# A change to a kernel

A Trainium2 kernel in Tile for eight cores. Each change is traced through the code before it is run; then its result is given, and at the end why.

## The inputs

From the reference program:

~~~python
D_MODEL = 1024
BATCH = 1
SEQ = 2048
DEPTH = 1
N_MIXERS = 4
N_HEADS = 16
HEAD_DIM = D_MODEL // N_HEADS
D_FF = ((8 * D_MODEL // 3 + 127) // 128) * 128
SHORT_CONV_K = 3
CONFORMER_K = 31
FFN_CONV_K = 3
FOX_Q_BLOCK = 128
MOBA_BLOCK = 256
MOBA_TOPK = 3
MOBA_Q_CHUNK = 64
ALIBI_MAX_EXP = 8.0
RMS_EPS = 1e-6
LN_EPS = 1e-5
NEG_INF = -1e30
kernel_name = 'hybrid_interleaved_conv_fox_moba_block'
_drawn_inputs = setup_float32
def setup_float32(seed: int = 0) -> dict:
    key = jax.random.key(0)
    ks = iter(jax.random.split(key, 40))
    f32 = jnp.float32
    D = D_MODEL
    def w(shape, fan_in, mult=1.0):
        return jax.random.normal(next(ks), shape, f32) * (mult * fan_in ** -0.5)
    def gain(shape):
        return 1.0 + 0.02 * jax.random.normal(next(ks), shape, f32)
    def bias(shape):
        return 0.02 * jax.random.normal(next(ks), shape, f32)
    n_a, n_b, n_c, n_d = [len(range(m, DEPTH, N_MIXERS)) for m in range(N_MIXERS)]
    return {
        'x': jax.random.normal(next(ks), (BATCH, SEQ, D), f32),
        'c': jax.random.normal(next(ks), (BATCH, D), f32),
        'ln_mix_g': gain((DEPTH, D)),
        'ln_ffn_g': gain((DEPTH, D)),
        'ada_w': w((DEPTH, D, 6 * D), D, 0.5),
        'ada_b': bias((DEPTH, 6 * D)),
        'ffn_up': w((DEPTH, D, 2 * D_FF), D),
        'ffn_conv': w((DEPTH, FFN_CONV_K, D_FF), FFN_CONV_K),
        'ffn_down': w((DEPTH, D_FF, D), D_FF),
        'sc_in': w((n_a, D, 3 * D), D),
        'sc_conv': w((n_a, SHORT_CONV_K, D), SHORT_CONV_K),
        'sc_out': w((n_a, D, D), D),
        'cf_in': w((n_b, D, 2 * D), D),
        'cf_dw': w((n_b, CONFORMER_K, D), CONFORMER_K),
        'cf_dw_b': bias((n_b, D)),
        'cf_ln_g': gain((n_b, D)),
        'cf_ln_b': bias((n_b, D)),
        'cf_out': w((n_b, D, D), D),
        'fox_in': w((n_c, D, 3 * D + N_HEADS), D),
        'fox_bf': jax.random.uniform(next(ks), (n_c, N_HEADS), f32, 1.0, 4.0),
        'fox_qn': gain((n_c, HEAD_DIM)),
        'fox_kn': gain((n_c, HEAD_DIM)),
        'fox_out': w((n_c, D, D), D),
        'moba_in': w((n_d, D, 3 * D), D),
        'moba_qn': gain((n_d, HEAD_DIM)),
        'moba_kn': gain((n_d, HEAD_DIM)),
        'moba_out': w((n_d, D, D), D),
    }
def setup_float32(seed=0):
    import zlib
    import numpy as np
    out = dict(_drawn_inputs(seed))
    spreads = {}
    factors = {'ln_mix_g': 4.511, 'ln_ffn_g': 39.138}
    for name, (base, spread) in spreads.items():
        noise = np.random.default_rng([zlib.crc32(name.encode()), seed]).standard_normal(out[name].shape)
        drawn = base * np.exp(spread * noise) if base else spread * noise
        out[name] = jnp.asarray(drawn.astype(out[name].dtype))
    for name, factor in factors.items():
        out[name] = (out[name] * factor).astype(out[name].dtype)
    return out
def setup_inputs():
    return {k: jnp.asarray(v).astype(jnp.bfloat16) for k, v in setup_float32(0).items()}
~~~

## The kernel

This version passes the check below.

~~~python
import concourse.bass as bass
import concourse.tile as tile
from concourse import mybir
from concourse.libnrt import PhysicalAddress
from concourse.masks import make_identity
from concourse.replica_groups import get_dma_mask_from_physical, logical_to_physical_core_id
BF = mybir.dt.bfloat16
F32 = mybir.dt.float32
ACT = mybir.ActivationFunctionType
ALU = mybir.AluOpType
D = 1024
DFF = 2816
NJ = DFF // 128
RMS_EPS = 1e-6
GROUPS = [list(range(8))]
PIECES = ((0, 0, 512), (0, 512, 512), (1, 0, 256), (1, 256, 256), (1, 512, 256), (1, 768, 128), (1, 896, 128))
def input_shard_spec():
    return {}
def kernel(tc, ins, outs):
    nc = tc.nc
    x = ins["x"][0]
    out = outs[0][0]
    with (
        tc.sbuf_pool(name="cst", bufs=1) as cst,
        tc.sbuf_pool(name="wk", bufs=1) as wk,
        tc.sbuf_pool(name="tmp", bufs=3) as tmp,
        tc.sbuf_pool(name="wpool", bufs=1) as wp,
        tc.psum_pool(name="psum", bufs=8) as pp,
        tc.manual_schedule(engines={mybir.EngineType.PE, mybir.EngineType.SP}),
    ):
        def psum(dt=F32):
            return pp.tile([128, 512 if dt == F32 else 1024], dt, name="ps", tag="ps")
        def after(load, inst):
            tc.add_manual_dep(
                load.ins, inst.ins.name,
                mybir.DependencyInfo(mybir.DependencyClass.Sync, mybir.DependencyReason.DATA),
                reason="leave the DMA engines to the exchange",
            )
        def to_all(cc, sem, dst, src):
            for arm in tc.SwitchCoreId([mybir.EngineType.Pool], n=128):
                rank = arm.logical % 8
                me = logical_to_physical_core_id(arm.logical)
                peers = [logical_to_physical_core_id(arm.logical - rank + r) for r in range(8)]
                masks = [get_dma_mask_from_physical(me, p) if p != me else 0xFFFF for p in peers]
                free, engines = set(range(16)), {}
                for p, m in sorted(zip(peers, masks), key=lambda pm: bin(pm[1]).count("1")):
                    pick = sorted(e for e in free if m >> e & 1)[:2]
                    free -= set(pick)
                    engines[p] = sum(1 << e for e in pick)
                send = []
                for p in peers:
                    to = PhysicalAddress.from_phys(p)
                    send.append(
                        bass.RemoteDMATransfer(
                            dma_engine_mask=engines[p], src=src,
                            dst=bass.Dst(dst(rank), rid=to.rid, pnc=to.pnc, write_sem=sem.sem),
                        )
                    )
                cc.remote_dma_fused(send)
        c_sb = cst.tile([128, 8], BF, name="c_sb")
        ada1 = cst.tile([128, 8, 256], BF, name="ada1")
        xin = [wk.tile([128, D], BF, name=f"x{t}", tag="e2k", bufs=6) for t in range(2)]
        xh = wk.tile([4, D], BF, name="xh", tag="e2k", bufs=6)
        rows = cst.tile([106, 128], BF, name="rows")
        b1 = cst.tile([1, 256], BF, name="b1")
        b2 = cst.tile([4, 128], BF, name="b2")
        ada_w = ins["ada_w"][0].rearrange("(p j) n -> p j n", j=8)
        for arm in tc.SwitchCoreId([mybir.EngineType.SP], n=128):
            rank = arm.logical % 8
            r0, c0 = rank * 256, rank * 256
            def load_ada(j):
                nc.sync.dma_start(out=ada1[:, j : j + 4, :], in_=ada_w[:, j : j + 4, c0 : c0 + 256])
            nc.sync.dma_start(out=xin[0][:], in_=x[r0 : r0 + 128, :])
            nc.sync.dma_start(out=c_sb[:], in_=ins["c"][0].rearrange("(p j) -> p j", j=8))
            load_ada(0)
            h0 = (r0 + 2044) % 2048
            nc.sync.dma_start(out=xh[:], in_=x[h0 : h0 + 4, :])
            load_ada(4)
            nc.sync.dma_start(out=b1[:], in_=ins["ada_b"][:, c0 : c0 + 256])
            nc.sync.dma_start(out=xin[1][:], in_=x[r0 + 128 : r0 + 256, :])
        pid_sp = nc.sync.partition_id()
        pid = nc.vector.partition_id()
        sc_in = ins["sc_in"][0].rearrange("(k p) n -> p k n", p=128)
        off = {"b": 0, "c": D, "x": 2 * D}
        win = {}
        def load_in(typ, half, q=None, ks=(0, 8)):
            if (typ, half) not in win:
                win[typ, half] = wp.tile([128, 8, 512], BF, name="wbig", tag="wbig", bufs=6)
            o, n = (0, 512) if q is None else (q * 256, 256)
            c0 = off[typ] + half * 512 + o
            k0, k1 = ks
            return nc.sync.dma_start(
                out=win[typ, half][:, k0:k1, o : o + n], in_=sc_in[:, k0:k1, c0 : c0 + n]
            )
        load_in("c", 0, 0)
        nc.sync.dma_start(out=rows[24:32], in_=ins["ln_mix_g"][0].rearrange("(k p) -> k p", p=128))
        nc.sync.dma_start(out=rows[32:40], in_=ins["ln_ffn_g"][0].rearrange("(k p) -> k p", p=128))
        nc.sync.dma_start(out=rows[0:24], in_=ins["sc_conv"][0].rearrange("t (k p) -> (t k) p", p=128))
        nc.sync.dma_start(out=rows[40:106], in_=ins["ffn_conv"][0].rearrange("t (k p) -> (t k) p", p=128))
        nc.sync.dma_start(
            out=b2[:],
            in_=ins["ada_b"][0][bass.ds(pid_sp * 512 + 2048, 512)].rearrange("(r c) -> r c", c=128),
        )
        m1 = cst.tile([8, 256], F32, name="m1")
        m2 = cst.tile([32, 128], BF, name="m2")
        xT = wk.tile([128, 8, 272], BF, name="xT")[:, :, 12:272]
        hT = wk.tile([128, 8, 272], BF, name="hT")[:, :, 12:272]
        with tc.collective(replica_groups=GROUPS, shared_outs=[m1[:], m2[:]], sems=2) as cc:
            with tc.manual_schedule(
                engines={mybir.EngineType.DVE, mybir.EngineType.Activation, mybir.EngineType.Pool}
            ):
                warm = cst.tile([128, 512], BF, name="warm")
                nc.vector.memset(warm[:], 0.0)
                ident = cst.tile([128, 128], BF, name="ident")
                make_identity(nc, ident[:])
                identf = cst.tile([128, 128], F32, name="identf")
                ones = cst.tile([128, 128], BF, name="ones")
                nc.vector.memset(ones[:], 1.0 / D)
                mhalf = cst.tile([128, 4], F32, name="mhalf")
                nc.vector.memset(mhalf[:], -0.5)
                maskt = cst.tile([128, 8], F32, name="maskt")
                nc.vector.memset(maskt[:], 1.0)
                nc.vector.memset(maskt[:, 0:1], 0.0)
                mask = cst.tile([128, 1], F32, name="mask")
                nc.vector.tensor_copy(identf[:], ident[:])
                nc.vector.tensor_copy(mask[:], maskt[:, bass.ds(pid, 1)])
                cs = cst.tile([128, 8], BF, name="cs")
                nc.scalar.activation(cs[:], warm[:, 0:8], ACT.Silu)
                nc.scalar.activation(cs[:], c_sb[:], ACT.Silu)
                ps_w, ps_m1 = psum(), psum()
                def keep_warm(n):
                    for _ in range(n):
                        nc.tensor.matmul(
                            ps_w[:, 0:256], lhsT=warm[:, 0:128], rhs=warm[:, 0:256], start=True, stop=True
                        )
                def squares(t):
                    n = 512 if t == 0 else 768
                    junk = tmp.tile([128, 768], BF, name="junk", tag="f4")
                    junk2 = tmp.tile([128, 512], BF, name="junk2", tag="ta")
                    ma = wk.tile([128, 1], F32, name=f"ma{t}")
                    mb = wk.tile([128, 1], F32, name=f"mb{t}")
                    nc.scalar.activation(junk[:, 0:n], xin[t][:, 0:n], ACT.Square, scale=1.0 / 32.0, accum_out=ma[:])
                    nc.vector.scalar_tensor_tensor(
                        junk2[:, 0 : 1024 - n], xin[t][:, n:1024], 1.0 / D, xin[t][:, n:1024], ALU.mult, ALU.mult,
                        accum_out=mb[:],
                    )
                    return ma, mb
                def rstd_of(t, ma, mb):
                    ms = wk.tile([128, 1], F32, name=f"ms{t}")
                    nc.vector.scalar_tensor_tensor(ms[:], ma[:], RMS_EPS, mb[:], ALU.add, ALU.add)
                    r = wk.tile([128, 1], F32, name=f"rs{t}")
                    nc.gpsimd.tensor_tensor(r[:], ms[:], mhalf[:, 0:1], ALU.pow)
                    return r
                def scale_x(t, r):
                    xx = wk.tile([128, D], BF, name=f"xx{t}", tag="e2k", bufs=6)
                    nc.vector.tensor_scalar(xx[:, 0:768], xin[t][:, 0:768], r[:], None, ALU.mult)
                    nc.scalar.activation(xx[:, 768:1024], xin[t][:, 768:1024], ACT.Copy, scale=r[:])
                    return xx
                def raw(t, ps, ks=range(8)):
                    for k in ks:
                        nc.tensor.transpose(
                            ps[:, k * 128 : k * 128 + 128], xin[t][:, k * 128 : (k + 1) * 128], ident[:]
                        )
                def raw_out(t, ps):
                    nc.scalar.activation(
                        xT[:, :, 4 + t * 128 : 132 + t * 128], ps[:].rearrange("p (k t) -> p k t", k=8), ACT.Copy
                    )
                def normed(t, xx, ks=range(8)):
                    for k in ks:
                        nc.tensor.transpose(
                            ps_n[k // 4][:, (k % 4) * 256 + t * 128 : (k % 4) * 256 + t * 128 + 128],
                            xx[:, k * 128 : (k + 1) * 128], ident[:],
                        )
                def mod_row(js):
                    for j in js:
                        nc.tensor.matmul(
                            ps_m1[0:1, 0:256], lhsT=cs[:, j : j + 1], rhs=ada1[:, j, :], start=j == 0, stop=j == 7
                        )
                keep_warm(11)
                misc, ps_c1 = psum(), psum()
                ps_x0 = psum(BF)
                raw(0, ps_x0, range(7))
                for k in range(8):
                    nc.tensor.matmul(
                        misc[:, k * 4 : k * 4 + 4], lhsT=xh[:, k * 128 : (k + 1) * 128], rhs=ident[0:4, 0:4],
                        start=True, stop=True,
                    )
                xhT = misc[:, 0:32].rearrange("p (k t) -> p k t", k=8)
                ma0, mb0 = squares(0)
                sqh = wk.tile([128, 8, 4], BF, name="sqh")
                nc.scalar.activation(sqh[:], xhT, ACT.Square)
                r0 = rstd_of(0, ma0, mb0)
                mod_row(range(8))
                xx0 = scale_x(0, r0)
                m1s = cst.tile([1, 256], F32, name="m1s")
                m1_ready = nc.vector.tensor_tensor(m1s[:], ps_m1[0:1, 0:256], b1[:], ALU.add)
                nc.tensor.matmul(
                    ps_c1[:, 32:64], lhsT=ones[:], rhs=sqh[:].rearrange("p k t -> p (k t)"), start=True, stop=True
                )
                raw(0, ps_x0, (7,))
                ps_n = [psum(BF) for _ in range(2)]
                normed(0, xx0)
                ps_x1 = psum(BF)
                raw(1, ps_x1)
                keep_warm(9)
                ma1, mb1 = squares(1)
                to_all(cc, cc.sems[0], lambda r: m1[r : r + 1, :], m1s[:])
                cc.wait_inc(cc.sems[0], 16, acquire=[m1[:]])
                raw_out(0, ps_x0)
                r1 = rstd_of(1, ma1, mb1)
                nc.vector.tensor_copy(xT[:, :, 0:4], xhT)
                mh = wk.tile([128, 4], F32, name="mh")
                nc.vector.tensor_reduce(
                    mh[:], ps_c1[:, 32:64].rearrange("p (k t) -> p t k", k=8), mybir.AxisListType.X, ALU.add
                )
                mhe = wk.tile([128, 4], F32, name="mhe")
                nc.vector.tensor_scalar(mhe[:], mh[:], RMS_EPS, None, ALU.add)
                rh = wk.tile([128, 4], F32, name="rh")
                nc.gpsimd.tensor_tensor(rh[:], mhe[:], mhalf[:], ALU.pow)
                xx1 = scale_x(1, r1)
                xhn = wk.tile([128, 8, 4], F32, name="xhn")
                nc.tensor.matmul(misc[:, 64:170], lhsT=rows[:], rhs=ident[0:106, 0:106], start=True, stop=True)
                cols = cst.tile([128, 106], F32, name="cols")
                nc.vector.tensor_copy(cols[:], misc[:, 64:170])
                nc.vector.tensor_tensor(
                    xhn[:], xT[:, :, 0:4], rh[:].unsqueeze(1).to_broadcast([128, 8, 4]), ALU.mult
                )
                normed(1, xx1, (0, 4))
                for h in range(2):
                    nc.tensor.transpose(ps_c1[:, h * 8 : h * 8 + 8], m1[0:8, h * 128 : h * 128 + 128], identf[0:8, 0:8])
                normed(1, xx1, (1, 5, 2, 6, 3, 7))
                keep_warm(6)
                mod1 = ps_c1[:, 0:16].rearrange("p (h r) -> p h r", h=2)
                gs1 = cst.tile([128, 8], F32, name="gs1")
                sh1 = cst.tile([128, 8], F32, name="sh1")
                nc.vector.scalar_tensor_tensor(
                    gs1[:].rearrange("p (r h) -> p h r", h=2), mod1[:, :, 4:8], 1.0,
                    cols[:, 24:32].rearrange("p (r h) -> p h r", h=2), ALU.add, ALU.mult,
                )
                nc.vector.tensor_copy(sh1[:].rearrange("p (r h) -> p h r", h=2), mod1[:, :, 0:4])
                hh = wk.tile([128, 8, 4], F32, name="hh")
                nc.vector.scalar_tensor_tensor(
                    hh[:], xhn[:], mask[:], gs1[:].unsqueeze(2).to_broadcast([128, 8, 4]), ALU.mult, ALU.mult
                )
                K_FIRST = (0, 4, 1, 5, 2, 6, 3, 7)
                for k in K_FIRST:
                    if k == 1:
                        nc.vector.scalar_tensor_tensor(
                            hT[:, :, 0:4], sh1[:].unsqueeze(2).to_broadcast([128, 8, 4]), mask[:], hh[:], ALU.mult, ALU.add
                        )
                    src = ps_n[k // 4][:, (k % 4) * 256 : (k % 4) * 256 + 256]
                    if k >= 4:
                        nc.vector.tensor_scalar(
                            hT[:, k, 4:260], src, gs1[:, k : k + 1], sh1[:, k : k + 1], ALU.mult, ALU.add
                        )
                    else:
                        nc.scalar.activation(
                            hT[:, k, 4:260], src, ACT.Identity, bias=sh1[:, k : k + 1], scale=gs1[:, k : k + 1]
                        )
                raw_out(1, ps_x1)
                ones1 = cst.tile([128, 128], F32, name="ones1")
                nc.vector.memset(ones1[:], 1.0)
            after(load_in("x", 0, 0), m1_ready)
            load_in("c", 0, 1)
            load_in("x", 0, 1)
            ada2 = wp.tile([128, 8, 512], BF, name="ada2", tag="L8", bufs=4, padded_shape=[128, 8, 528])
            for q in range(2):
                load_in("c", 1, q)
                load_in("x", 1, q)
            nc.sync.dma_start(
                out=ada2[:],
                in_=ada_w[:, :, bass.ds(pid_sp * 512 + 2048, 512)],
            )
            load_in("b", 0)
            load_in("b", 1)
            def mm_in(ps, typ, j, k, a=0, b=260):
                nc.tensor.matmul(
                    ps[:, 0 : b - a], lhsT=win[typ, j // 4][:, k, (j % 4) * 128 : (j % 4) * 128 + 128],
                    rhs=hT[:, k, a:b], start=k == 0, stop=k == 7,
                )
            cv = wp.tile([128, 8, 264], F32, name="cv", tag="L8", bufs=4)[:, :, 0:258]
            def conv_mix(j, pc, px):
                cx = tmp.tile([128, 260], BF, name="cx")
                nc.scalar.activation(cx[:], pc[:, 0:260], ACT.Copy)
                p = tmp.tile([128, 260], F32, name="p", tag="ta")
                nc.vector.tensor_tensor(p[:], px[:, 0:260], cx[:], ALU.mult)
                t1 = tmp.tile([128, 258], F32, name="t1", tag="tb")
                nc.scalar.activation(t1[:], p[:, 2:260], ACT.Copy, scale=cols[:, 16 + j : 17 + j])
                t2 = tmp.tile([128, 258], F32, name="t2", tag="tc")
                nc.vector.scalar_tensor_tensor(t2[:], p[:, 1:259], cols[:, 8 + j : 9 + j], t1[:], ALU.mult, ALU.add)
                nc.vector.scalar_tensor_tensor(cv[:, j, :], p[:, 0:258], cols[:, j : j + 1], t2[:], ALU.mult, ALU.add)
            grp = {(typ, j): psum() for typ in ("c", "x") for j in (0, 1)}
            for typ in ("c", "x"):
                for k in K_FIRST:
                    for j in (0, 1):
                        mm_in(grp[typ, j], typ, j, k)
            for j in (0, 1):
                conv_mix(j, grp["c", j], grp["x", j])
            for j in range(2, 8):
                pc, px = psum(), psum()
                for k in range(8):
                    mm_in(pc, "c", j, k)
                if j == 6:
                    ps_m2 = psum()
                    for b in range(4):
                        for i in range(8):
                            nc.tensor.matmul(
                                ps_m2[:, b : b + 1], lhsT=ada2[:, i, b * 128 : b * 128 + 128], rhs=cs[:, i : i + 1],
                                start=i == 0, stop=i == 7,
                            )
                    m2c = cst.tile([128, 4], BF, name="m2c")
                    nc.vector.tensor_copy(m2c[:], ps_m2[:, 0:4])
                for k in range(8):
                    mm_in(px, "x", j, k)
                conv_mix(j, pc, px)
                if j == 7:
                    ps_t2 = psum(BF)
                    nc.tensor.transpose(ps_t2[0:4, 0:128], m2c[:], ident[:])
                    m2s = cst.tile([4, 128], BF, name="m2s")
                    m2_ready = nc.vector.tensor_tensor(m2s[:], ps_t2[0:4, 0:128], b2[:], ALU.add)
                    to_all(cc, cc.sems[1], lambda r: m2[4 * r : 4 * r + 4, :], m2s[:])
                    cc.wait_inc(cc.sems[1], 16, acquire=[m2[:]])
                    wout = []
                    sc_out = ins["sc_out"][0].rearrange("(k p) n -> p k n", p=128)
                    for half in range(2):
                        w = wp.tile([128, 8, 512], BF, name=f"wout{half}", tag="L8", bufs=4)
                        for o in (0, 256):
                            c0 = half * 512 + o
                            ld = nc.sync.dma_start(out=w[:, :, o : o + 256], in_=sc_out[:, :, c0 : c0 + 256])
                            if c0 == 0:
                                after(ld, m2_ready)
                        wout.append(w)
                    up = ins["ffn_up"][0].rearrange("(k p) n -> p k n", p=128)
                    down = ins["ffn_down"][0].rearrange("(k p) n -> p k n", p=128)
                    wu = {}
                    wd = []
                    for q in range(NJ // 2):
                        for typ, o in (("u", 0), ("g", DFF)):
                            w = wp.tile([128, 8, 256], BF, name="wup", tag="wup", bufs=11)
                            nc.sync.dma_start(out=w[:], in_=up[:, :, o + q * 256 : o + q * 256 + 256])
                            wu[typ, q] = w
                        for i in {4: (0,), 5: (1,), 6: (2,), 7: (3,), 10: (4, 5)}.get(q, ()):
                            n = min(4, NJ - 4 * i)
                            w = wp.tile([128, 4, D], BF, name="wbig", tag="wbig", bufs=6)
                            nc.sync.dma_start(out=w[:, :n], in_=down[:, 4 * i : 4 * i + n, :])
                            wd.append(w)
        gat = wk.tile([128, 8, 272], BF, name="gat")[:, :, 14:272]
        spans = ((0, 130), (130, 258))
        def b_block(h, j):
            a, b = spans[h]
            pb = psum()
            for k in range(8):
                mm_in(pb, "b", j, k, a + 2, b + 2)
            nc.vector.tensor_tensor(gat[:, j, a:b], pb[:, 0 : b - a], cv[:, j, a:b], ALU.mult)
        for j in range(8):
            b_block(0, j)
        for j in range(2):
            b_block(1, j)
        ps_c2 = psum(BF)
        nc.tensor.transpose(ps_c2[:, 0:32], m2[:], ident[0:32, 0:32])
        mod2 = cst.tile([128, 32], F32, name="mod2")
        nc.vector.tensor_copy(mod2[:], ps_c2[:, 0:32])
        gs2 = cst.tile([128, 8], F32, name="gs2")
        nc.vector.scalar_tensor_tensor(gs2[:], mod2[:, 16:24], 1.0, cols[:, 32:40], ALU.add, ALU.mult)
        sh2 = mod2[:, 8:16]
        row2 = nc.dram_tensor("row2", [8, 128], BF)
        nc.gpsimd.dma_start(out=row2[:], in_=m2[24:32, :])
        gt2 = wk.tile([128, D], BF, name="gt2", tag="e2k", bufs=6)
        nc.gpsimd.dma_start(out=gt2[:], in_=row2[:].rearrange("r c -> (r c)").unsqueeze(0).to_broadcast([128, D]))
        gt1 = mod2[:, 0:8]
        x1T = wk.tile([128, 8, 272], BF, name="x1T")[:, :, 14:272]
        h2T = wk.tile([128, 8, 272], BF, name="h2T")[:, :, 14:272]
        def out_proj(h, j):
            a, b = spans[h]
            py = psum()
            for k in range(8):
                nc.tensor.matmul(
                    py[:, 0 : b - a], lhsT=wout[j // 4][:, k, (j % 4) * 128 : (j % 4) * 128 + 128],
                    rhs=gat[:, k, a:b], start=k == 0, stop=k == 7,
                )
            nc.vector.scalar_tensor_tensor(
                x1T[:, j, a:b], py[:, 0 : b - a], gt1[:, j : j + 1], xT[:, j, 2 + a : 2 + b], ALU.mult, ALU.add
            )
            sq = tmp.tile([128, 130], BF, name="sq", bufs=10)
            nc.scalar.activation(sq[:, 0 : b - a], x1T[:, j, a:b], ACT.Square)
            return sq
        sh2m = cst.tile([128, 8], F32, name="sh2m")
        nc.vector.tensor_scalar(sh2m[:], sh2, mask[:], None, ALU.mult)
        def ssq(h, sqs):
            s0 = 2 if h == 0 else 0
            ps = psum()
            for j in range(8):
                nc.tensor.matmul(ps[:, 0:1], lhsT=sqs[j][:, s0 : s0 + 128], rhs=ones[:, 0:1], start=j == 0, stop=j == 7)
            for j in range(8 if h == 0 else 0):
                nc.tensor.matmul(ps[:, 1:3], lhsT=ones[:], rhs=sqs[j][:, 0:2], start=j == 0, stop=j == 7)
            n = 3 if h == 0 else 1
            ms = wk.tile([128, 4], F32, name=f"n_ms{h}")
            r = wk.tile([128, 4], F32, name=f"n_r{h}")
            nc.vector.tensor_scalar(ms[:, :n], ps[:, :n], RMS_EPS, None, ALU.add)
            nc.gpsimd.tensor_tensor(r[:, 0:1], ms[:, 0:1], mhalf[:, 0:1], ALU.pow)
            diag = wk.tile([128, 128], F32, name=f"diag{h}")
            nc.vector.tensor_scalar(diag[:], identf[:], r[:, 0:1], None, ALU.mult)
            if h == 0:
                rb = wk.tile([128, 2], F32, name="rb")
                nc.gpsimd.tensor_tensor(rb[:], ms[:, 1:3], mhalf[:, 0:2], ALU.pow)
                return diag, rb
            return diag
        def spread(diag, h):
            ps = psum()
            nc.tensor.matmul(ps[:, 0:128], lhsT=ones1[:], rhs=diag[:], start=True, stop=True)
            bs = wk.tile([128, 128], F32, name=f"bs{h}")
            nc.scalar.activation(bs[:], ps[:, 0:128], ACT.Copy)
            return ps, bs
        def before(r):
            u = wk.tile([128, 8, 2], F32, name="u")
            nc.vector.tensor_tensor(
                u[:], x1T[:, :, 0:2], r[:].unsqueeze(1).to_broadcast([128, 8, 2]), ALU.mult
            )
            v = wk.tile([128, 8, 2], F32, name="v")
            nc.vector.scalar_tensor_tensor(
                v[:], u[:], mask[:], gs2[:].unsqueeze(2).to_broadcast([128, 8, 2]), ALU.mult, ALU.mult
            )
            nc.vector.tensor_tensor(
                h2T[:, :, 0:2], v[:], sh2m[:].unsqueeze(2).to_broadcast([128, 8, 2]), ALU.add
            )
        def modulate(h, k, bc):
            a, b = (2, 130) if h == 0 else spans[1]
            t = tmp.tile([128, 128], F32, name="hn", bufs=4)
            if k in ((5, 7) if h == 0 else (1, 3, 5, 7)):
                nc.gpsimd.tensor_tensor(t[:], x1T[:, k, a:b], bc[1][:], ALU.mult)
                if h == 0:
                    nc.scalar.activation(
                        h2T[:, k, a:b], t[:], ACT.Identity, bias=sh2[:, k : k + 1], scale=gs2[:, k : k + 1]
                    )
                else:
                    nc.gpsimd.tensor_scalar(
                        h2T[:, k, a:b], t[:], gs2[:, k : k + 1], sh2[:, k : k + 1], ALU.mult, ALU.add
                    )
            else:
                nc.vector.scalar_tensor_tensor(
                    t[:], x1T[:, k, a:b], gs2[:, k : k + 1], bc[0][:, 0:128], ALU.mult, ALU.mult
                )
                nc.scalar.activation(h2T[:, k, a:b], t[:], ACT.Identity, bias=sh2[:, k : k + 1])
        x1n = [wk.tile([128, D], BF, name=f"x1n{t}", tag="e2k", bufs=6) for t in range(2)]
        def x1_nat(t):
            ps = psum(BF)
            for k in range(8):
                nc.tensor.transpose(ps[:, k * 128 : k * 128 + 128], x1T[:, k, 2 + t * 128 : 130 + t * 128], ident[:])
            nc.scalar.activation(x1n[t][:], ps[:], ACT.Copy)
        act = [wk.tile([128, 256], BF, name=f"act{j}") for j in range(NJ)]
        def mm_u(pu, j, k, a, n):
            q, o = j // 2, (j % 2) * 128
            nc.tensor.matmul(
                pu[:, 0 : n + 2], lhsT=wu["u", q][:, k, o : o + 128], rhs=h2T[:, k, a : a + n + 2],
                start=k == 0, stop=k == 7,
            )
        def mm_g(pg, j, k, a, n):
            q, o = j // 2, (j % 2) * 128
            nc.tensor.matmul(
                pg[:, 0:n], lhsT=wu["g", q][:, k, o : o + 128], rhs=h2T[:, k, a + 2 : a + n + 2],
                start=k == 0, stop=k == 7,
            )
        def glu(j, a, n, pu, pg):
            w = [cols[:, 40 + 22 * i + j : 41 + 22 * i + j] for i in range(3)]
            t1 = tmp.tile([128, 256], F32, name="f1", tag="ta")
            nc.scalar.activation(t1[:, :n], pu[:, 2 : n + 2], ACT.Copy, scale=w[2])
            t2 = tmp.tile([128, 256], F32, name="f2", tag="tb")
            nc.vector.scalar_tensor_tensor(t2[:, :n], pu[:, 1 : n + 1], w[1], t1[:, :n], ALU.mult, ALU.add)
            t3 = tmp.tile([128, 256], F32, name="f3", tag="tc")
            nc.vector.scalar_tensor_tensor(t3[:, :n], pu[:, 0:n], w[0], t2[:, :n], ALU.mult, ALU.add)
            s = tmp.tile([128, 256], F32, name="f4", tag="f4")
            nc.scalar.activation(s[:, :n], t3[:, :n], ACT.Silu)
            nc.vector.tensor_tensor(act[j][:, a : a + n], pg[:, 0:n], s[:, :n], ALU.mult)
        def ffn(j, a, n):
            pu, pg = psum(), psum()
            for k in range(8):
                mm_u(pu, j, k, a, n)
            for k in range(8):
                mm_g(pg, j, k, a, n)
            glu(j, a, n, pu, pg)
        def ffn_pair(j0, a, n, aside=None):
            ps = [(psum(), psum()) for _ in range(2)]
            for k in range(8):
                if aside and k == 6:
                    aside()
                for i in range(2):
                    mm_u(ps[i][0], j0 + i, k, a, n)
                    mm_g(ps[i][1], j0 + i, k, a, n)
            for i in range(2):
                glu(j0 + i, a, n, *ps[i])
        SPLIT = 8
        sqa = [out_proj(0, j) for j in range(8)]
        for j in range(2, 4):
            b_block(1, j)
        diag_a, rb = ssq(0, sqa)
        for j in range(4, 8):
            b_block(1, j)
        bc_a = spread(diag_a, 0)
        before(rb)
        sqb = []
        for j in range(8):
            sqb.append(out_proj(1, j))
            modulate(0, j, bc_a)
        half_b = []
        def ssq_b():
            with tc.high_priority():
                half_b.append(ssq(1, sqb))
        ffn_pair(0, 0, 128, ssq_b)
        ffn(2, 0, 128)
        with tc.high_priority():
            bc_b = spread(half_b[0], 1)
        for j in range(3, SPLIT):
            ffn(j, 0, 128)
            for k in {3: (1, 3, 5, 7, 0, 2), 4: (4, 6)}.get(j, ()):
                modulate(1, k, bc_b)
        for j in range(2):
            ffn(j, 128, 128)
        for j in range(2, SPLIT):
            ffn(j, 128, 128)
        for j in range(SPLIT, NJ):
            ffn(j, 0, 256)
            if j - SPLIT in (2, 4):
                x1_nat((j - SPLIT) // 2 - 1)
        res = wk.tile([128, 2, D], BF, name="res")
        land = [wp.tile([128, 7 * 512], BF, name=f"land{b}", tag="L8", bufs=4) for b in range(4)]
        with tc.collective(replica_groups=GROUPS, shared_outs=[b[:] for b in land], sems=len(PIECES)) as cc:
            last = PIECES[-1]
            tail = [wp.tile([128, 16, 128], BF, name="wup", tag="wup", bufs=11) for _ in range(2)]
            for i, w in enumerate(wd):
                n = min(4, NJ - 4 * i)
                nc.gpsimd.tensor_tensor(
                    tail[i // 4][:, (i % 4) * 4 : (i % 4) * 4 + n, :], w[:, 0:n, 896:1024],
                    gt2[:, 896:1024].unsqueeze(1).to_broadcast([128, n, 128]), ALU.mult,
                )
            for t, c0, n in PIECES:
                ps = psum()
                if (t, c0, n) == last:
                    nc.tensor.matmul(ps[:, :n], lhsT=x1T[:, 7, 130:258], rhs=ident[:], start=True, stop=False)
                    for j in range(NJ):
                        nc.tensor.matmul(
                            ps[:, :n], lhsT=act[j][:, 128:256], rhs=tail[j // 16][:, j % 16, :],
                            start=False, stop=j == NJ - 1,
                        )
                    nc.vector.tensor_copy(res[:, t, c0 : c0 + n], ps[:, :n])
                    continue
                for j in range(NJ):
                    nc.tensor.matmul(
                        ps[:, :n], lhsT=act[j][:, t * 128 : t * 128 + 128],
                        rhs=wd[j // 4][:, j % 4, c0 : c0 + n], start=j == 0, stop=j == NJ - 1,
                    )
                for i in range(0, n, 256):
                    m, c = min(n, 256), c0 + i
                    o = tmp.tile([128, 256], F32, name="o", tag="ta")
                    nc.vector.tensor_tensor(
                        o[:, :m], ps[:, i : i + m], gt2[:, c : c + m], ALU.mult
                    )
                    nc.vector.tensor_tensor(res[:, t, c : c + m], o[:, :m], x1n[t][:, c : c + m], ALU.add)
            def landing(i):
                t, c0, n = PIECES[i]
                if n == 128:
                    return whole(t, 768, 256)[:, :, c0 - 768 : c0 - 640]
                return whole(t, c0, n)
            def whole(t, c0, n):
                at = 7 * (c0 % 512)
                return land[2 * t + c0 // 512][:, at : at + 7 * n].rearrange("p (r n) -> p r n", r=7)
            out_r = out.rearrange("(r t p) f -> t p r f", t=2, p=128)
            for arm in tc.SwitchCoreId([mybir.EngineType.Pool, mybir.EngineType.SP, mybir.EngineType.Activation], n=128):
                rank = arm.logical % 8
                root = logical_to_physical_core_id(arm.logical - rank)
                if rank == 0:
                    cc.wait_entry_barrier(synchronizes=[b[:] for b in land])
                    total = sum(
                        bin(get_dma_mask_from_physical(logical_to_physical_core_id(arm.logical + r), root)).count("1")
                        for r in range(1, 8)
                    )
                    for i in range(len(PIECES)):
                        cc.wait_inc(cc.sems[i], total, acquire=[landing(i)])
                    for t, c0, n in PIECES[:-2] + ((1, 768, 256),):
                        nc.scalar.dma_start(out=out_r[t][:, 0, c0 : c0 + n], in_=res[:, t, c0 : c0 + n])
                        nc.sync.dma_start(out=out_r[t][:, 1:8, c0 : c0 + n], in_=whole(t, c0, n))
                else:
                    me = logical_to_physical_core_id(arm.logical)
                    to = PhysicalAddress.from_phys(root)
                    for i, (t, c0, n) in enumerate(PIECES):
                        cc.remote_dma(
                            landing(i)[:, rank - 1, :], res[:, t, c0 : c0 + n], remote_sem=cc.sems[i],
                            pid=to.pnc, routing_id=to.rid, dma_engine_mask=get_dma_mask_from_physical(me, root),
                        )
~~~

## The check

Each version is built for the chip and then run in the instruction-level simulator with its race detector on. The run must end, and the outputs must be finite and agree with the reference within bounds. A version can fail by a data race, a semaphore race, a deadlock, NaN or inf, wrong values, a read of memory that it has not written, or a refusal by the build. The simulator fills memory that was never written with NaN and refuses most reads of bytes that still belong to an earlier tile. Tile gives a tile its slot at its first write; tiles of one tag take their slots in the order in which the code first writes them, while other ready work may be reordered; a deadlock over slots is found when the kernel is built.

## Change 1, to the kernel above

~~~diff
--- before.py
+++ after.py
@@ -222,13 +222,15 @@
                 nc.tensor.matmul(misc[:, 64:170], lhsT=rows[:], rhs=ident[0:106, 0:106], start=True, stop=True)
                 cols = cst.tile([128, 106], F32, name="cols")
                 nc.vector.tensor_copy(cols[:], misc[:, 64:170])
-                nc.vector.tensor_tensor(
-                    xhn[:], xT[:, :, 0:4], rh[:].unsqueeze(1).to_broadcast([128, 8, 4]), ALU.mult
-                )
-                normed(1, xx1, (0, 4))
+                rhm = wk.tile([128, 4], F32, name="rhm")
+                nc.gpsimd.tensor_scalar(rhm[:], rh[:], mask[:], None, ALU.mult)
+                nc.gpsimd.tensor_tensor(
+                    xhn[:], xT[:, :, 0:4], rhm[:].unsqueeze(1).to_broadcast([128, 8, 4]), ALU.mult
+                )
+                normed(1, xx1, (0, 1, 2, 3))
                 for h in range(2):
                     nc.tensor.transpose(ps_c1[:, h * 8 : h * 8 + 8], m1[0:8, h * 128 : h * 128 + 128], identf[0:8, 0:8])
-                normed(1, xx1, (1, 5, 2, 6, 3, 7))
+                normed(1, xx1, (4, 5, 6, 7))
                 keep_warm(6)
                 mod1 = ps_c1[:, 0:16].rearrange("p (h r) -> p h r", h=2)
                 gs1 = cst.tile([128, 8], F32, name="gs1")
@@ -238,16 +240,15 @@
                     cols[:, 24:32].rearrange("p (r h) -> p h r", h=2), ALU.add, ALU.mult,
                 )
                 nc.vector.tensor_copy(sh1[:].rearrange("p (r h) -> p h r", h=2), mod1[:, :, 0:4])
+                sh1m = cst.tile([128, 8], F32, name="sh1m")
                 hh = wk.tile([128, 8, 4], F32, name="hh")
-                nc.vector.scalar_tensor_tensor(
-                    hh[:], xhn[:], mask[:], gs1[:].unsqueeze(2).to_broadcast([128, 8, 4]), ALU.mult, ALU.mult
-                )
-                K_FIRST = (0, 4, 1, 5, 2, 6, 3, 7)
+                nc.gpsimd.tensor_tensor(hh[:], xhn[:], gs1[:].unsqueeze(2).to_broadcast([128, 8, 4]), ALU.mult)
+                nc.gpsimd.tensor_scalar(sh1m[:], sh1[:], mask[:], None, ALU.mult)
+                nc.gpsimd.tensor_tensor(
+                    hT[:, :, 0:4], hh[:], sh1m[:].unsqueeze(2).to_broadcast([128, 8, 4]), ALU.add
+                )
+                K_FIRST = (4, 0, 5, 1, 6, 2, 7, 3)
                 for k in K_FIRST:
-                    if k == 1:
-                        nc.vector.scalar_tensor_tensor(
-                            hT[:, :, 0:4], sh1[:].unsqueeze(2).to_broadcast([128, 8, 4]), mask[:], hh[:], ALU.mult, ALU.add
-                        )
                     src = ps_n[k // 4][:, (k % 4) * 256 : (k % 4) * 256 + 256]
                     if k >= 4:
                         nc.vector.tensor_scalar(
~~~

### Trace

**Step 1. Hunks in order.**
- Hunk 1a: a new SBUF tile `rhm` [128, 4] F32 in `wk`, written by `nc.gpsimd.tensor_scalar` from `rh` and `mask`. `xhn` moves from Vector to GpSimd and multiplies by `rhm`.
- Hunk 1b: `normed(1, xx1, (0, 4))` becomes `(0, 1, 2, 3)`, and the later call becomes `(4, 5, 6, 7)`. These touch PSUM tiles `ps_n[0]`, `ps_n[1]`, with the `m1` transposes into `ps_c1` between them.
- Hunk 2a: a new SBUF tile `sh1m` [128, 8] F32 in `cst`. `hh`, `sh1m` and `hT[:, :, 0:4]` are now made on GpSimd, before the k loop. The Vector write of the halo at `k == 1` goes away.
- Hunk 2b: `K_FIRST` changes from `(0, 4, 1, 5, 2, 6, 3, 7)` to `(4, 0, 5, 1, 6, 2, 7, 3)`. The name is used by the modulation loop and again by the first projection groups.

**Step 2. Are the GpSimd operands legal?** The Trainium skill's PSUM page says GpSimd cannot touch PSUM. `rh`, `rhm` and `mask` are SBUF tiles. `xT[:, :, 0:4]` is SBUF, filled by `nc.vector.tensor_copy(xT[:, :, 0:4], xhT)`, which takes the PSUM read on Vector. `gs1` and `sh1` are SBUF tiles written on Vector from `mod1`. `hh`, `sh1m` and `hT` are SBUF too. No operand is in PSUM. The shapes are [128, 8, 4] throughout, with `rhm` broadcast over dim 1 and `gs1`, `sh1m` over dim 2. A GpSimd `tensor_tensor` with a broadcast operand and a GpSimd `tensor_scalar` with pointer scalars both appear elsewhere in the file (`tail`, `modulate`), on SBUF operands. Nothing is refused here.

**Step 3. Is the halo value the same?** Before, the value was xT·rh·mask·gs1 + sh1·mask. Now `rhm` = rh·mask, `xhn` = xT·rhm, `hh` = xhn·gs1, `sh1m` = sh1·mask, and the sum goes to `hT[:, :, 0:4]`. On rank 0 the mask is 0 and the halo is 0 both ways; on other ranks the mask is 1. The result agrees up to F32 rounding.

**Step 4. Can the Pool queue's new order wait for itself?** Pool order in this stretch is: pow for `r0`, the send of `m1s`, the wait on `cc.sems[0]`, pow for `r1`, pow for `rh`, `rhm`, `xhn`, `hh`, `sh1m`, `hT`. `xhn` needs the Vector copy into `xT[:, :, 0:4]`, which stands in Vector's order before `mhe`. `hh` needs `gs1`, which needs `cols` and the `m1` transposes. Those transposes sit on PE after `normed(1, xx1, (0, 1, 2, 3))`, which needs `xx1`, hence `r1`, which Pool issues earlier. Vector's remaining work before `gs1` asks Pool only for `r1`. Every arrow points backward in code order, so there is no cycle. Each Pool instruction here is partition-wise, and the tracked dependencies cover the order between them.

**Step 5. Is each `ps_n` half whole before it is read?** `ps_n[0]` gets columns `(k % 4) * 256 + 128` for k = 0 to 3 in the first call, and `ps_n[1]` for k = 4 to 7 in the second. The t = 0 halves came from `normed(0, xx0)`. All eight k are still covered once. The modulation loop first takes k = 4 from `ps_n[1]` on Vector, then k = 0 from `ps_n[0]` on Scalar, alternating to k = 3. Each tile is one bank (1024 BF16 values, 2 KiB), and each bank has one reader engine: `k >= 4` Vector, else Scalar. There is no bank meeting between the two readers, and every `hT[:, k, 4:260]` is written.

**Step 6. Does the removed `if k == 1` block leave the halo unwritten?** No: the new GpSimd add writes `hT[:, :, 0:4]` for all k before the loop, and the matmuls that read `hT[:, k, 0:260]` come later in code. That RAW dependency is tracked.

**Step 7. Second use of `K_FIRST`: does the accumulation group still open on its first matmul?** The code is:

`for typ in ("c", "x"): for k in K_FIRST: for j in (0, 1): mm_in(grp[typ, j], typ, j, k)`

and `mm_in` passes `start=k == 0, stop=k == 7`. The flags hang on the value of k, not on the position in the order. With the old tuple, k = 0 came first and k = 7 last, so they coincided. Trace `grp["c", 0]` with the new tuple:
- Trip 1, k = 4: start False, stop False. The product for k = 4 goes into columns 0:260, added to old bytes where a bit is set, overwriting where clear.
- Trip 2, k = 0: start True. The PSUM page says such a matmul clears the bits over the whole bank and overwrites. Columns 0:260 now hold only the k = 0 product; the k = 4 product is gone.
- Trip 3, k = 5: start False, adds. Then k = 1, 6, 2 add likewise.
- Trip 7, k = 7: stop True, adds.
- Trip 8, k = 3: start False, after the stop. The page says `last_mm` has no observable effect on hardware, so there this still adds.

On hardware the final content is the sum over k = 0, 1, 2, 3, 5, 6, 7. One of eight contraction blocks is missing. The same happens in all four groups (c and x, j = 0 and 1). PE completes matmuls in program order, so no schedule in which the code order holds restores it.

**Step 8. Does the stale content of trip 1 survive?** The start at k = 0 spans the same 260 columns and 128 partitions, so whatever trip 1 added to, NaN included, is replaced. The final sum is finite. Whether the simulator objects to trip 1 itself, as an accumulation onto bytes of the slot's earlier tile, is not shown by the printed lines.

**Step 9. Is the loss large enough?** `conv_mix(0, …)` and `conv_mix(1, …)` use these groups. Losing 128 of 1024 terms gives about 35 percent relative error in each of c and x, roughly 50 percent in their product. It reaches `cv[:, 0:2, :]`, a quarter of the mixer's channels, then `gat` and all of `out_proj`. With `ln_mix_g` scaled by 4.511, the product of three projections is large beside x, so this is not rounding. Groups with `range(8)` (j from 2, and `b_block`) stay right.

**Step 10. Weighing.** The move to GpSimd and the regrouped transposes hold. The reordered `K_FIRST` against `start=k == 0` drops the k = 4 block in four groups on every core, on every schedule. A refusal at the opening accumulation on a reused bank is possible but not certain. The forecast is finite, wrong outputs.

Verdict before the run: it gives wrong values (chance of passing: 3 in 100).

### Result

The version read memory that it had not written, or went out of bounds.

~~~text
concourse.bass_interp.WorkerFailure: Worker process crashed during simulation: 1 (exit code 1), 2 (exit code 1), 3 (exit code 1), 4 (exit code 1), 6 (exit code 1), 7 (exit code 1), 8 (exit code 1)
Worker 1 raised RuntimeError: Attempt to read data for psum tensor ps_1355 (id: 9) accessed memory that's potentially conflicting with
- ps_1058 (line 32, id: 2)
(The other workers' errors are in this exception's `raised`, and on stderr.)
~~~

## Trying a fix

Step 7 found it: `K_FIRST` opens with k = 4, while `mm_in` starts at `k == 0`. The accumulating first matmul reads bytes in `ps_1355`, likely one of the `grp` tiles, that still belong to the slot's earlier tile `ps_1058`, a refusal that step 10 allowed.

~~~diff
--- before.py
+++ after.py
@@ -275,8 +275,8 @@
             load_in("b", 0)
             load_in("b", 1)
-            def mm_in(ps, typ, j, k, a=0, b=260):
+            def mm_in(ps, typ, j, k, a=0, b=260, ks=range(8)):
                 nc.tensor.matmul(
                     ps[:, 0 : b - a], lhsT=win[typ, j // 4][:, k, (j % 4) * 128 : (j % 4) * 128 + 128],
-                    rhs=hT[:, k, a:b], start=k == 0, stop=k == 7,
+                    rhs=hT[:, k, a:b], start=k == ks[0], stop=k == ks[-1],
                 )
             cv = wp.tile([128, 8, 264], F32, name="cv", tag="L8", bufs=4)[:, :, 0:258]
@@ -295,5 +295,5 @@
                 for k in K_FIRST:
                     for j in (0, 1):
-                        mm_in(grp[typ, j], typ, j, k)
+                        mm_in(grp[typ, j], typ, j, k, ks=K_FIRST)
             for j in (0, 1):
                 conv_mix(j, grp["c", j], grp["x", j])
~~~

With `ks=K_FIRST` the four groups start at k = 4 and stop at k = 3, so nothing accumulates on old bytes and all eight products stay in the sum. Groups that take `range(8)` keep their flags. No tile, slot or queue order is added. The remaining risk is a fault in the new GpSimd halo chain that the crash may have hidden; its operands are in SBUF and its waits point backward, so a pass is likely. Chance of passing: 91 in 100.

The patched version passed the check.

The run confirms that the patched version passes, GpSimd halo chain and new `K_FIRST` order included; it was not run on a chip. The patch cures the fault: the flags now follow the order in which the four `grp` groups walk k, and no wait is added. It gives up nothing of the change. `K_FIRST` is passed to no other matmul group, so no further place needs mending.

## Why change 1 failed

The rule that decides the case is on the Trainium skill's PSUM page: the first matmul of an accumulation group must carry the flag that clears the written bits, unless its bits are already clear or its region was first set to zero and no matmul carries the flag. For `ps_1355` neither exception holds, and in all four groups the flag came one trip late. What protected these lines before was the old `K_FIRST`, which began with 0 and ended with 7.

A chip would be harmed: by that page, seven of eight blocks would remain in four groups, without an error (not run).

The trace in hindsight. Step 7 found the cause. Step 8 left open what the check settles: "Whether the simulator objects to trip 1 itself, as an accumulation onto bytes of the slot's earlier tile, is not shown by the printed lines." The printed check says that the simulator "refuses most reads of bytes that still belong to an earlier tile", and an accumulating matmul reads its destination wherever a bit is set. Eight tiles (`ps_w`, `ps_m1`, `misc`, `ps_c1`, `ps_x0`, two `ps_n`, `ps_x1`) fill the eight slots before `grp`, so every `grp` bank is reused. The refusal comes before any output is compared, so the wrong values that step 10 ranked first were never reached.

Step 4 also errs in listing "the wait on `cc.sems[0]`" in Pool's order. `cc.wait_inc` without blocking executes nothing; later accesses to `m1`, here the PE transposes, wait for the count. Its conclusion of no cycle stands, and the patched version, which keeps that Pool order, passed. Step 9's sizes were not tested by any run.

To carry over. When a change reorders a contraction loop whose start flag tests the index's value, check that the first trip, and no later one, carries it. The stop flag should follow the last trip too, though on the chip it has no observable effect. If the opening matmul lacks start on a reused PSUM slot where written bits are still set and the new tile has written nothing yet, expect this simulator to refuse the stale read before wrong values can appear.
